# A change to a kernel

A Trainium2 kernel in raw Bass. Each change is traced through the code before it is run; then its result is given, and at the end why.

## The inputs

From the reference program:

~~~python
D_MODEL = 1024
BATCH = 1
SEQ = 512
DEPTH = 1
CTX_LEN = 256
GRID_W = 64
MIX_WIDTH = 2 * D_MODEL
SSD_DINNER = MIX_WIDTH // 2
SSD_HEADDIM = 64
SSD_HEADS = SSD_DINNER // SSD_HEADDIM
SSD_GROUPS = 2
SSD_STATE = 64
SSD_CHUNK = 128
SSD_CONV_CH = SSD_DINNER + 2 * SSD_GROUPS * SSD_STATE
GDN_WIDTH = MIX_WIDTH - SSD_DINNER
GDN_HEADDIM = 128
GDN_HEADS = GDN_WIDTH // GDN_HEADDIM
GDN_CHUNK = 64
GDN_CONV_CH = 3 * GDN_WIDTH
CONV_K = 5
N_DIR = 2
D_FF = 4 * D_MODEL
EPS = 1e-6
IN_SIZES = (SSD_DINNER, SSD_CONV_CH, N_DIR * SSD_HEADS, GDN_CONV_CH, GDN_WIDTH, N_DIR * GDN_HEADS, N_DIR * GDN_HEADS)
IN_DIM = sum(IN_SIZES)
_first_inputs = first_inputs
_narrow_inputs = first_inputs
DEPTH_2 = 2
MLA_HEADS = 8
QK_NOPE_DIM = 64
QK_ROPE_DIM = 32
V_HEAD_DIM = 64
Q_LORA_RANK = 384
KV_LORA_RANK = 256
ROPE_THETA = 10000.0
Q_BLOCK = 128
MLA_WIDTH = MLA_HEADS * V_HEAD_DIM
POOL_WINDOWS = (2, 4, 8, 16)
POOL_GROUP_DIM = 64
SG_HEADS = 4
SG_HEAD_DIM = 64
SG_CHUNK = 128
def setup_inputs(seed=0):
    out = dict(first_inputs(seed))
    for name, value in second_inputs(seed + 1).items():
        if name != "x":
            out[name + "_2"] = value
    return out
def setup_inputs(seed=0):
    import zlib
    import numpy as np
    out = dict(_drawn_inputs(seed))
    spreads = {}
    factors = {'ssd_D': 8.0,
     'mix_norm_2': 8.0,
     'q_norm_2': 8.0,
     'kv_norm_2': 8.0,
     'w_uq_2': 6.133,
     'pool_scale_2': 8.0,
     'sg_norm_2': 8.0,
     'b_s_2': 8.0,
     'ffn_norm_2': 7.516}
    for name, (base, spread) in spreads.items():
        noise = np.random.default_rng([zlib.crc32(name.encode()), seed]).standard_normal(out[name].shape)
        drawn = base * np.exp(spread * noise) if base else spread * noise
        out[name] = __import__('jax').numpy.asarray(drawn.astype(out[name].dtype))
    for name, factor in factors.items():
        out[name] = (out[name] * factor).astype(out[name].dtype)
    return out
~~~

## The kernel

This version passes the check below. Parts that the changes do not touch are left out, as marked.

~~~python
import numpy as np
from contextlib import ExitStack
import concourse.bass as bass
from concourse import mybir
F32, F32R, BF16, I32 = mybir.dt.float32, mybir.dt.float32r, mybir.dt.bfloat16, mybir.dt.int32
ACT = mybir.ActivationFunctionType
ALU = mybir.AluOpType
AX = mybir.AxisListType
P = 128
D = 1024
KB = D // P
CTX, LAT = 256, 512
# ... lines 13 to 24 left out
MH, MN = 8, 64
NEG = -1e30
CONVW = 2 + CTX + 2 + (LAT // ROW) * (ROW + 2)
def jobs():
# ... lines 29 to 31 left out
    for l in range(2):
        out += [(f"win{l}", 8, 12, 1), (f"uk{l}", 8, 1, 1), (f"uv{l}", 8, 1, 1), (f"uq{l}", 6, 4, 1),
# ... lines 34 to 38 left out
JOBS = jobs()
# ... lines 40 to 42 left out
        self.u0 = sum(j[2] for j in JOBS[:i])
        self.b0 = sum(j[2] // j[3] for j in JOBS[:i] if not j[0].startswith("uv"))
        self.next_kc = JOBS[i + 1][1] if i + 1 < len(JOBS) else None
JOB = {j[0]: Job(i) for i, j in enumerate(JOBS)}
# ... lines 47 to 78 left out
def layout(x, c, ctx, c_ctx, w_mod, b_mod, norm1_g, w_in, ssd_conv_w, ssd_conv_b, ssd_dt_bias, ssd_A_log,
# ... lines 80 to 107 left out
    for l in range(2):
# ... lines 109 to 112 left out
        cols = np.concatenate([np.concatenate([96 * h + 64 + r(16), 96 * h + 80 + r(16), 96 * h + 80 + r(16),
                                               96 * h + 64 + r(16), 96 * h + r(64)]) for h in range(MH)])
        def joined(w, n):
            return np.ascontiguousarray(w.reshape(-1, n, P, w.shape[2]).transpose(0, 2, 1, 3).reshape(-1, P, n * w.shape[2]))
        stream[f"uq{l}"] = joined(units(np.asarray(w_uq_2)[l], cols), 2)
        wk = np.asarray(w_ukv_2)[l]
        stream[f"uk{l}"] = joined(units(wk, np.concatenate([128 * h + r(64) for h in range(MH)])), 4)
        stream[f"uv{l}"] = joined(wk[:, np.concatenate([128 * h + 64 + r(64) for h in range(MH)])].reshape(2, P, 512), 2)
# ... lines 121 to 164 left out
        if self.per is not None and name in self.per:
# ... lines 166 to 182 left out
def build_kernel(nc, a, out):
    ctx = ExitStack()
    with ctx:
        base = 16512
        tensors = {}
        def at(name, kb, shape, dt=F32):
            tensors[name] = nc.alloc_sbuf_tensor_at(name, [shape[0], int(np.prod(shape[1:]))], dt, offset=base + int(kb * 1024))
            return tensors[name]
# ... lines 191 to 194 left out
        bank = [ctx.enter_context(nc.psum_tensor(f"bank{i}", [P, 512], F32)) for i in range(8)]
        raw = [at(f"raw{s}", 4 * s, (P, 1024)) for s in range(2)]
        whi = [at(f"whi{s}", 8 + 4 * s, (P, 1024), F32R) for s in range(2)]
        wlo = [at(f"wlo{s}", 16 + 4 * s, (P, 1024), F32R) for s in range(2)]
# ... lines 199 to 261 left out
        hi_ready, lo_ready, unit_done, out_taken = (sem(n) for n in ("hi_ready", "lo_ready", "unit_done", "out_taken"))
# ... lines 263 to 294 left out
        def pe_products(pe, need, u, k, out, rhi, rlo, kc, cols, start=True, stop=True, each=None):
            pe.wait_ge(hi_ready, u + 1)
            pe.wait_ge(lo_ready, u + 1)
            for s in range(kc):
                if each is not None:
                    need(each)
                w_hi, w_lo = whi[k][:, s * P:(s + 1) * P], wlo[k][:, s * P:(s + 1) * P]
# ... lines 302 to 304 left out
            mm.then_inc(unit_done, 1)
        def split_hi(act, u, k, kc):
            act.wait_ge(raw_loaded[k], 16 * (u // 2 + 1) if isinstance(u, int) else u * 8 + (16 - 8 * k))
            if not isinstance(u, int) or u >= 2:
                act.wait_ge(unit_done, u - 1)
            act.activation(whi[k][:, 0:kc * P], raw[k][:, 0:kc * P], ACT.Identity).then_inc(hi_ready, 1)
        def split_lo(dve, u, k, kc):
            dve.wait_ge(hi_ready, u + 1)
            if not isinstance(u, int) or u >= 2:
                dve.wait_ge(unit_done, u - 1)
            dve.tensor_tensor(wlo[k][:, 0:kc * P], raw[k][:, 0:kc * P], whi[k][:, 0:kc * P].bitcast(F32),
# ... lines 316 to 341 left out
        C, DB0, S, KD, PM, DT0, DT1, VN, QE, QKD, VB = ([at(f"{n}{q}", kb + 2 * q, (P, 512)) for q in range(4)] for n, kb in (
            ("C", 0), ("DB", 8), ("S", 36), ("KD", 52), ("PM", 140), ("DU", 148), ("DT1", 156), ("VN", 164), ("QE", 172),
            ("QKD", 180), ("VB", 188)))
# ... lines 345 to 406 left out
            return src.rearrange("p d c h -> p c d h"), gparts[:, a].rearrange("p (c d h) -> p c d h", c=c[1] - c[0], d=2)
        def rowcol(i, n=1):
            return ex(rowsel[:, i:i + 1], P)
        def ex(ap, n):
            return ap.broadcast_to((P, n))
        def b4(ap, n=4):
            return ap.unsqueeze(1).broadcast_to((P, n, ap.shape[1]))
        def h4(t, n=4):
            return t.rearrange("p (h t) -> p h t", h=n)
        def scal4(ap, w):
            return ap.unsqueeze(2).broadcast_to((P, ap.shape[1], w))
        rsy = [at(f"rsy{g}", 203.125 + 2 * g, (P, LAT)) for g in range(2)]
        ynb = [at(f"ynb{s}", kb, (P, 4 * LAT)) for s, kb in enumerate((44, 52))]
        yshi, yslo = at("yshi", 60, (P, KB * LAT), F32R), at("yslo", 140, (P, KB * LAT), F32R)
        yghi, yglo = at("yghi", 124, (P, KB * LAT), F32R), at("yglo", 164, (P, KB * LAT), F32R)
        gate = at("gate", 100, (P, KB * LAT))
        sqo, tmo, rso = ([at(f"{n}{s}", kb + 2 * s, (P, LAT)) for s in range(2)] for n, kb in (("sqo", 36), ("tmo", 40), ("rso", 52)))
        xr = at("xr", 180, (P, KB * LAT))
        bhi, blo = at("bhi", 36, (P, KB * LAT), F32R), at("blo", 52, (P, KB * LAT), F32R)
        ahi, alo = at("ahi", 68, (P, KB * LAT), F32R), at("alo", 84, (P, KB * LAT), F32R)
        sqr = [at(f"sqr{s}", 100 + 2 * s, (P, LAT)) for s in range(2)]
        rsx, rskv = at("rsx", 104, (P, LAT)), at("rskv", 106, (P, LAT))
        tt = [at(f"tt{s}", 108 + 2 * s, (P, LAT)) for s in range(2)]
        rt = [at(f"rt{s}", 112 + 2 * s, (P, LAT)) for s in range(2)]
        pf = at("pf", 116, (P, 12 * LAT))
        vts = at("vts", 116, (P, 8 * P))
        chi, clo = at("chi", 140, (P, 5 * LAT), F32R), at("clo", 150, (P, 5 * LAT), F32R)
        vh = at("vh", 160, (P, 4 * LAT))
# ... lines 435 to 441 stand in the diff
        rope = at("rope", 196, (P, LAT))
        cntb = at("cntb", 198, (P, 2 * LAT))
        bsb = at("bsb", 202, (P, 2 * P))
        wpb = at("wpb", 203, (P, P))
        smal = at("smal", 203.5, (P, 9))
        rkt, lnt = at("rkt", 203.625, (P, 4)), at("lnt", 203.6875, (P, 4))
        lnb = at("lnb", 203.75, (P, LAT))
        accx = at("accx", 205.75, (P, LAT))
        fm = at("fm", 35.25, (P, 8))
        qh, kh = at("qh", 68, (P, MH * LAT)), at("kh", 84, (P, MH * LAT))
        px = [at(f"px{s}", kb, (P, 528)) for s, kb in enumerate((36, 38.0625, 40.125, 52, 54.0625))]
        accq, acckv = at("accq", 56.25, (P, LAT)), at("acckv", 60, (P, LAT))
        vsq = [at(f"vsq{s}", 62 + 2 * s, (P, LAT)) for s in range(2)]
        posb = at("posb", 140, (64, LAT), I32)
        ra, rb = (at(n, k, (64, LAT)) for n, k in (("ra", 142), ("rb", 144)))
        block_names = ("q_ready", "q_used", "t_ready", "t_hi", "t_lo", "back_loaded", "xr_loaded", "v_ready", "tab_loaded",
                  "rope_step", "rope_sin", "a_hi", "xsq_ready", "sq_added", "gln", "grs_ready",
                  "rb_ready", "c_hi",
                  "vt_copied", "u_gelu", "qk_ln",
                  "qk_rs", "uv_taken", "kr_copied",
                  "fin_pool", "out_stored")
        (q_ready, q_used, t_ready, t_hi, t_lo, back_loaded, xr_loaded, v_ready, tab_loaded,
         rope_step, rope_sin, a_hi, xsq_ready, sq_added, gln, grs_ready,
         rb_ready, c_hi,
         vt_copied, u_gelu, qk_ln,
         qk_rs, uv_taken, kr_copied,
         fin_pool, out_stored) = (sem(n) for n in block_names)
        s2_full, mx_ready, e_ready, pn_ready, tp_full, pt_ready, pv_done, pd_ready, pw_full, relu_ready, f_hi, f_lo, silu_ready, v_sq, v_sum_full, v_ln, v_rs, gv_ready, vt_full, ws_full, mix_t, mix_lo, qk_sum_full, uk_full, uq_full, kr_ready, ray_ready, tm_ready, fin_dve, gsum_full, c_lo, a_lo, taken, v_gelu, mix_hi, ra_ready = (
            gram_full, at_ready, dec_ready, kd_ready, gb_full, nv_ready, dr_full, zeroed, e5_full, pm_ready, cum_taken, gp_ready, row_parts, qsq_ready, qsum_full, ksq_ready, rk_ready, s_ready, ks_full, o_full, o_added, r_ready, s_full, ktm_full, egb_full, qe_ready, d64_ready, dt64_ready, dt_ready, p5_full, inv_done[0], inv_done[1], inv_done[2], y_taken, l_ready, sc_copied)
        s2_full_0, mx_ready_0, e_ready_0, pn_ready_0, tp_full_0, pt_ready_0, pv_done_0, pd_ready_0, pw_full_0, relu_ready_0, f_hi_0, f_lo_0, silu_ready_0, v_sq_0, v_sum_full_0, v_ln_0, v_rs_0, gv_ready_0, vt_full_0, ws_full_0, mix_t_0, mix_lo_0, qk_sum_full_0, uk_full_0, uq_full_0, kr_ready_0, ray_ready_0, tm_ready_0, fin_dve_0, gsum_full_0, c_lo_0, a_lo_0, taken_0, v_gelu_0, mix_hi_0, ra_ready_0 = (
            12, 24, 24, 20, 24, 24, 24, 8, 24, 48, 3, 2, 11, 8, 8, 8, 3, 20, 20, 16, 16, 20, 20, 20, 16, 16, 24, 24, 24, 24, 65, 65, 65, 8, 32, 4)
        def blk(t, b, n=1):
# ... lines 474 to 479 stand in the diff
        def ffn_jobs(l):
            return [(JOB[f"gu{l}{j}"], JOB[f"dn{l}{j}"]) for j in range(3)]
        width = [kc for _, kc, n, _ in JOBS for _ in range(n)]
        def next_width(u):
            return width[u + 2] if u + 2 < len(width) else None
        outs = [("wout", 8)] + [(f"{n}{j}", 8) for j in range(4) for n in ("up", "down")]
        for l in range(2):
            outs += [(f"win{l}", 12), (f"uk{l}", 4), (f"uq{l}", 8), (f"wo{l}", 8)]
            for j in range(3):
                outs += [(f"gu{l}{j}", JOB[f"gu{l}{j}"].n), (f"dn{l}{j}", 8)]
        first_out, _o = {}, 0
        for n, k in outs:
            first_out[n] = _o
            _o += k
        GROUP = {"wout": 0, "down3": 1, "wo0": 2, "dn02": 3, "wo1": 4, "dn12": 5}
        ring = {}
        for gr in range(6):
            for b in range(1, KB):
                for w in ("x", "y") if gr == 1 else ("x",):
                    ring[w, gr, b] = len(ring)
            if gr in (1, 3):
                for i in (1, 2, 4):
                    ring["c", gr // 2, i] = len(ring)
        def f_up(j, b):
            return 8 * j + b
        def f_gu(l, j, i):
            return 32 + 22 * l + 8 * j + i
# ... lines 507 to 509 left out
        def _(sp_):
# ... lines 511 to 520 left out
            def stream(job):
# ... lines 522 to 529 left out
                if True:
                    for j in range(job.n):
# ... lines 532 to 535 left out
                        for m in late_mods(j):
                            if m == 16:
                                sp_.wait_ge(lo_out, 2 * KB)
                            elif m >= 20:
# ... lines 540 to 545 left out
            stream(JOB["qkvx"])
            def zg_load(b):
                u = JOB["zg"].u0 + b
# ... lines 549 to 596 left out
            tail = [(job, j) for job in (JOB[j[0]] for j in JOBS[2:]) for j in range(job.n)]
# ... lines 598 to 624 left out
            def load_scores(t, q):
                if t > NCTX:
                    sp_.wait_ge(o_full, 4 * (t - NCTX - 1) + q + 1)
                elif q == 0:
# ... lines 629 to 639 left out
            after_zg = JOB["wout"].u0
# ... lines 641 to 646 left out
            sp_.wait_ge(unit_done, after_zg)
# ... lines 648 to 710 left out
        def _(pe):
# ... lines 712 to 734 left out
            job = JOB["qkvx"]
# ... lines 736 to 765 left out
            def block_products(u, s):
# ... lines 767 to 771 left out
                w_hi, w_lo = whi[k][:, s * P:(s + 1) * P], wlo[k][:, s * P:(s + 1) * P]
# ... lines 773 to 778 left out
            for s in range(KB):
                pe.wait_ge(lo_out, 2 * (s + 1))
                for u in range(2):
                    mm = block_products(u, s)
                    if s == KB - 1:
                        mm.then_inc(unit_done, 1)
            for u in range(2, job.n):
# ... lines 786 to 788 left out
                mm.then_inc(unit_done, 1)
# ... lines 790 to 850 left out
            def zg_half(b, half):
                u, k = JOB["zg"].u0 + b, b % 2
# ... lines 853 to 859 left out
                for s in range(4 * half, 4 * half + 4):
                    w_hi, w_lo = whi[k][:, s * P:(s + 1) * P], wlo[k][:, s * P:(s + 1) * P]
# ... lines 862 to 864 left out
                if half == 1:
                    mm.then_inc(unit_done, 1)
# ... lines 867 to 995 left out
            def key_rows(t, q):
                if t:
                    pe.wait_ge(s_ready, 4 * (t - 1) + q + 1)
                elif q < 2:
# ... lines 1000 to 1088 left out
            def passes(out, w_hi, w_lo, x_hi, x_lo, start, stop):
                pe.matmul(out, w_hi, x_hi, start=start, stop=False)
                pe.matmul(out, w_hi, x_lo, start=False, stop=False)
                return pe.matmul(out, w_lo, x_hi, start=False, stop=stop)
            def unit(u, o, hi, lo, order, ready=None, start=True, stop=True):
                k, dst = u % 2, bank[o % 2][:, :]
                pe.wait_ge(lo_ready, u + 1)
                if start and o >= 2:
                    pe.wait_ge(taken, taken_0 + o - 1)
                for n, s in enumerate(order):
# ... lines 1099 to 1101 left out
                    mm = passes(dst, whi[k][:, c], wlo[k][:, c], blk(hi, s), blk(lo, s), start and n == 0,
                                stop and n == len(order) - 1)
                mm.then_inc(unit_done, 1)
# ... lines 1105 to 1116 left out
            job = JOB["wout"]
            for k, (b, e) in enumerate(WOUT):
# ... lines 1119 to 1124 left out
                for s in range(KB):
                    if k == 0:
                        pe.wait_ge(t_lo, s + 1)
                    elif k == 6:
# ... lines 1129 to 1131 left out
                    mm = passes(dst, whi[u % 2][:, c], wlo[u % 2][:, c], blk(hi, s), blk(lo, s), e == 0 and s == 0,
                                e == 1 and s == KB - 1)
                mm.then_inc(unit_done, 1)
# ... lines 1135 to 1139 left out
            for j, (up, down) in enumerate(mlp_jobs()):
                for b in range(KB):
                    unit(up.u0 + b, first_out[up.name] + b, ahi, alo, blocks, (lambda s: (a_lo, a_lo_0 + s + 1)) if j + b == 0 else None)
                for b in range(KB):
                    unit(down.u0 + b, first_out[down.name] + b, bhi, blo, blocks, (lambda s: (f_lo, f_lo_0 + f_up(j, s) + 1)) if b == 0 else None)
            for l in range(2):
                g = 1 + 2 * l
                job, o = JOB[f"win{l}"], first_out[f"win{l}"]
                for i in range(12):
                    unit(job.u0 + i, o + i, ahi, alo, blocks, (lambda s: (a_lo, a_lo_0 + 8 * g + s + 1)) if i == 0 else None)
                    if i == 0:
                        if l == 0:
                            group_sum(g, accy, bank[6])
                        group_sum(g, accx, bank[7]).then_inc(gsum_full, 1)
                    elif i == 6:
# ... lines 1155 to 1161 left out
                    elif i == 7:
# ... lines 1163 to 1166 left out
                    elif i == 10:
# ... lines 1168 to 1172 left out
                                                  const("ident"))
                            mm.then_inc(vt_full, 1)
                u, o = JOB[f"uk{l}"].u0, first_out[f"uk{l}"]
                pe.wait_ge(lo_ready, u + 1)
                pe.wait_ge(c_lo, c_lo_0 + 5 * l + 5)
                for b in range(4):
                    pe.wait_ge(taken, taken_0 + o + b - 1)
                    for s in range(2):
                        c = slice((2 * b + s) * P, (2 * b + s + 1) * P)
                        mm = passes(bank[(o + b) % 2][:, :], whi[u % 2][:, c], wlo[u % 2][:, c], blk(chi, 3 + s), blk(clo, 3 + s), s == 0, s == 1)
                    mm.then_inc(unit_done if b == 3 else uk_full, 1)
                pe.wait_ge(vt_copied, 2 * l + 2)
                pe.wait_ge(tab_loaded, 32 + 48 * (l + 1))
                for b in range(2):
                    for e in range(2):
                        for c in range(4):
                            x = 2 * b + e
                            mm = pe.matmul(bank[2 + b][64 * e:64 * e + 64, c * P:(c + 1) * P],
                                           vts[:, (4 * b + c) * P + 64 * e:(4 * b + c) * P + 64 * e + 64], wsb[:, x * P:(x + 1) * P],
                                           start=True, stop=True)
                    mm.then_inc(ws_full, 1)
                u = JOB[f"uv{l}"].u0
                pe.wait_ge(lo_ready, u + 1)
                for t in range(4):
                    for s in range(2):
                        x = slice((3 + s) * LAT + t * P, (3 + s) * LAT + (t + 1) * P)
                        c = slice(s * LAT, (s + 1) * LAT)
                        pe.matmul(bank[4 + t][:, :], chi[:, x], whi[u % 2][:, c], start=(s == 0), stop=False)
# ... lines 1201 to 1233 stand in the diff
                        for e in range(2):
                            h = 2 * hp + e
                            mm = pe.matmul(bank[4 + hp % 2][64 * e:64 * e + 64, qb * P:(qb + 1) * P],
                                           vh[:, kb_ * LAT + h * 64:kb_ * LAT + (h + 1) * 64], pt[e][:, kb_ * P:(kb_ + 1) * P],
                                           start=(kb_ == 0), stop=(kb_ == 3))
                            if kb_ == 3:
# ... lines 1240 to 1245 stand in the diff
                        r = slice(64 * e, 64 * e + 64)
                        mm = pe.matmul(bank[7][r, :], wpb[r, b * 64:(b + 1) * 64], px[b][r, 0:LAT], start=True, stop=True)
                    mm.then_inc(pw_full, 1)
                scores(0)
                scores(1)
                for m in range(n_att):
                    if m + 2 < n_att:
                        scores(m + 2)
                    pe.wait_ge(pn_ready, pn_ready_0 + m0 + m + 1)
                    if m == 0:
                        pe.wait_ge(mix_lo, mix_lo_0 + 8 * l + 2)
                        pe.wait_ge(uv_taken, l + 1)
                    elif m >= 2:
                        pe.wait_ge(pt_ready, pt_ready_0 + m0 + m - 1)
                    for kb_ in range(4):
                        mm = pe.transpose(bank[(3, 6)[m % 2]][:, kb_ * P:(kb_ + 1) * P], eb[m % 3][:, kb_ * P:(kb_ + 1) * P], const("ident"))
                    mm.then_inc(tp_full, 1)
                    if m >= 2 and m % 2 == 0:
# ... lines 1264 to 1269 stand in the diff
                for b in range(KB):
                    unit(job.u0 + b, o + b, bhi, blo, tuple(place), (lambda s: (mix_lo, mix_lo_0 + 8 * l + place[s])) if b == 0 else None)
                g = 2 + 2 * l
                for j, (gu, dn) in enumerate(ffn_jobs(l)):
                    for b in range(gu.n):
                        unit(gu.u0 + b, first_out[gu.name] + b, ahi, alo, blocks, (lambda s: (a_lo, a_lo_0 + 8 * g + s + 1)) if j + b == 0 else None)
                        if j + b == 0:
                            group_sum(g, accx, bank[7]).then_inc(gsum_full, 1)
                    for b in range(KB):
                        unit(dn.u0 + b, first_out[dn.name] + b, bhi, blo, range(dn.kc),
                             (lambda s: (f_lo, f_lo_0 + f_gu(l, j, s) + 1)) if b == 0 else None)
            group_sum(5, accx, bank[7]).then_inc(gsum_full, 1)
        @block.scalar
        def _(act):
            need = Need(act)
            act.wait_ge(c_loaded, 16)
            for v in range(2):
                act.activation(c_rows[:, v * D:(v + 1) * D], c_rows[:, v * D:(v + 1) * D], ACT.Silu).then_inc(c_ready, 1)
            need(const_loaded, 32)
            need(x_loaded, 16)
            for b in range(KB):
                if b >= 2:
                    act.wait_ge(sq_used, b - 1)
                act.activation(sq[b % 2][:, :], v3(xt, KB)[:, b, :], ACT.Square).then_inc(sq_ready, 1)
            act.wait_ge(sq_used, KB)
            for bk, lo, hi in ((bank[5], 0, CTX), (bank[4], CTX, TOK)):
                act.activation(root[:, lo:hi], bk[:, 0:hi - lo], ACT.Ln, bias=EPS, scale=1.0 / D).then_inc(root_ready, 1)
            act.wait_ge(root_ready, 2)
            act.activation(rstd[:, :], root[:, :], ACT.Exp, scale=-0.5).then_inc(root_ready, 1)
            job = JOB["qkvx"]
# ... lines 1300 to 1309 left out
            def silu(u):
# ... lines 1311 to 1316 left out
                elif u < 24:
                    dst = sil
                elif u == 24:
# ... lines 1320 to 1347 left out
            for u in range(job.n + 2):
                if u < job.n:
                    act.wait_ge(unit_done, u + 1)
# ... lines 1351 to 1422 left out
            def query_square(h):
                if h == 0:
                    act.wait_ge(st_full, 10)
                elif h >= 2:
# ... lines 1427 to 1435 left out
            job = JOB["zg"]
            act.wait_ge(v_stored, 16)
            act.wait_ge(sil_ready, conv_ops(34))
            for b in range(16):
# ... lines 1440 to 1443 left out
                act.wait_ge(unit_done, b + job.u0 + 1)
# ... lines 1445 to 1505 left out
            def split(u):
                if next_width(u) is not None:
                    act.wait_ge(raw_loaded[u % 2], 16 * (u // 2 + 2))
                    act.wait_ge(unit_done, u + 1)
                    act.activation(whi[u % 2][:, 0:width[u + 2] * P], raw[u % 2][:, 0:width[u + 2] * P], ACT.Identity).then_inc(hi_ready, 1)
            def load_values(t, q):
# ... lines 1512 to 1514 left out
                elif t > 1:
# ... lines 1516 to 1543 left out
            split(JOB["wout"].u0 - 2)
            split(JOB["wout"].u0 - 1)
# ... lines 1546 to 1562 left out
            def stream_block(name, b):
                g = GROUP[name]
                act.wait_ge(taken, taken_0 + first_out[name] + b + 1)
# ... lines 1566 to 1568 left out
                if g == 1:
                    square(("y", g, b), blk(xr, b), accy, vc("final1", b, 1))
# ... lines 1571 to 1575 left out
            u0 = JOB["wout"].u0
# ... lines 1577 to 1594 left out
            split(u0)
            for h in range(GH):
# ... lines 1597 to 1601 left out
                if h % 2:
                    split(u0 + (h + 1) // 2)
            head_hi(GH - 1)
            for k in range(5, 16):
                split(u0 + k)
# ... lines 1607 to 1615 left out
            for j, (up, down) in enumerate(mlp_jobs()):
                for b in range(KB):
                    u, o = up.u0 + b, first_out[up.name] + b
                    split(u)
                    act.wait_ge(unit_done, u + 1)
                    act.activation(rt[b % 2][:, :], bank[o % 2][:, :], ACT.Relu).then_inc(relu_ready, 1)
                    act.wait_ge(taken, taken_0 + o + 1)
                    act.activation(blk(bhi, b), tt[b % 2][:, :], ACT.Identity).then_inc(f_hi, 1)
                for b in range(KB):
                    split(down.u0 + b)
# ... lines 1626 to 1630 left out
            for l in range(2):
# ... lines 1632 to 1635 left out
                job, o = JOB[f"win{l}"], first_out[f"win{l}"]
                for i in range(12):
                    split(job.u0 + i)
                    if i == 0:
                        group_rs(gr)
                        if l == 0:
# ... lines 1642 to 1644 left out
                            act.activation(rb0[:, :], lnb[:, :], ACT.Exp, scale=-0.5).then_inc(rb_ready, 1)
                    if i < 5:
                        act.wait_ge(taken, taken_0 + o + i + 1)
                        w = vc(f"qn{l}", i, 1) if i < 3 else vc(f"kvn{l}", i - 3, 1)
                        act.activation(blk(chi, i), blk(pf, i), ACT.Identity, scale=w).then_inc(c_hi, 1)
                        square(("c", l, i), blk(pf, i), accq if i < 3 else acckv)
                    elif i < 7:
                        b = i - 5
                        act.wait_ge(taken, taken_0 + o + i + 1)
# ... lines 1654 to 1656 left out
                    elif i == 8:
                        act.wait_ge(qk_sum_full, qk_sum_full_0 + l + 1)
                        act.activation(lnb[:, :], bank[6][:, :], ACT.Ln, bias=EPS, scale=1.0 / KVR)
                        act.activation(lnq[:, :], bank[7][:, :], ACT.Ln, bias=EPS, scale=1.0 / QR)
                        act.activation(lnt[:, :], bank[5][:, 0:4], ACT.Ln, bias=EPS, scale=1.0 / KVR).then_inc(qk_ln, 1)
                        act.wait_ge(qk_ln, l + 1)
                        act.activation(rskv[:, :], lnb[:, :], ACT.Exp, scale=-0.5)
                        act.activation(rq[:, :], lnq[:, :], ACT.Exp, scale=-0.5)
                        act.activation(rkt[:, :], lnt[:, :], ACT.Exp, scale=-0.5).then_inc(qk_rs, 1)
                        act.wait_ge(v_sum_full, v_sum_full_0 + l + 1)
                        act.wait_ge(qk_rs, l + 1)
                        for b, t in enumerate((lnb, lnq)):
                            act.activation(t[:, :], bank[2 + b][:, :], ACT.Ln, bias=EPS, scale=1.0 / 64).then_inc(v_ln, 1)
                        for b, t in enumerate((lnb, lnq)):
                            act.wait_ge(v_ln, v_ln_0 + 2 * l + b + 1)
                            act.activation(rv[b][:, :], t[:, :], ACT.Exp, scale=-0.5).then_inc(v_rs, 1)
                    elif i >= 10:
                        act.wait_ge(taken, taken_0 + o + i + 1)
                        act.activation(blk(pf, i), blk(pf, i), ACT.Gelu_apprx_tanh).then_inc(u_gelu, 1)
                for b in range(2):
                    act.wait_ge(vt_full, vt_full_0 + 2 * l + b + 1)
                    act.activation(vts[:, 4 * b * P:4 * (b + 1) * P], bank[4 + b][:, :], ACT.Identity).then_inc(vt_copied, 1)
                split(JOB[f"uk{l}"].u0)
                for b in range(2):
                    act.wait_ge(mix_t, mix_t_0 + 2 * l + b + 1)
                    act.activation(blk(bhi, 6 + b), rt[b][:, :], ACT.Identity).then_inc(mix_hi, 1)
                u = JOB[f"uv{l}"].u0
                split(u)
                act.wait_ge(unit_done, u + 1)
# ... lines 1686 to 1693 stand in the diff
                    act.wait_ge(tp_full, tp_full_0 + m0 + m + 1)
                    if m0 + m >= 2:
                        act.wait_ge(pv_done, pv_done_0 + m0 + m - 1)
                    act.activation(pt[m % 2][:, :], bank[(3, 6)[m % 2]][:, :], ACT.Identity).then_inc(pt_ready, 1)
                def out_hi(m):
                    act.wait_ge(pv_done, pv_done_0 + m0 + m + 1)
                    hp = m // 8
                    act.activation(blk(bhi, hp), bank[4 + hp % 2][:, :], ACT.Identity).then_inc(mix_hi, 1)
                def pooled_hi(b):
                    act.wait_ge(pw_full, pw_full_0 + 2 * l + b + 1)
                    act.activation(blk(bhi, 4 + b), bank[7][:, :], ACT.Identity, scale=vc(f"psc{l}", b, 1)).then_inc(mix_hi, 1)
                for m in range(n_att):
                    act.wait_ge(mx_ready, mx_ready_0 + m0 + m + 1)
                    if m >= 3:
                        act.wait_ge(tp_full, tp_full_0 + m0 + m - 2)
                    act.activation(eb[m % 3][:, :], bank[m % 3][:, :], ACT.Exp, bias=smal[:, m % 3:m % 3 + 1],
                                   accum_out=smal[:, 3 + m % 3:4 + m % 3]).then_inc(e_ready, 1)
                    if m >= 2:
# ... lines 1712 to 1717 stand in the diff
                copy_pt(n_att - 1)
                out_hi(n_att - 1)
                for b in range(KB):
                    split(JOB[f"wo{l}"].u0 + b)
                    stream_block(f"wo{l}", b)
                for j, (gu, dn) in enumerate(ffn_jobs(l)):
                    for b in range(gu.n):
                        o = first_out[gu.name] + b
                        split(gu.u0 + b)
                        if j + b == 0:
                            group_rs(2 + 2 * l)
                        act.wait_ge(taken, taken_0 + o + 1)
                        if b % 2 == 0:
                            act.activation(rt[1][:, :], rt[0][:, :], ACT.Silu).then_inc(silu_ready, 1)
                        else:
                            act.activation(blk(bhi, b // 2), tt[1][:, :], ACT.Identity).then_inc(f_hi, 1)
                    for b in range(KB):
                        split(dn.u0 + b)
                        if j == 2:
                            stream_block(dn.name, b)
            group_rs(5)
        @block.vector
        def _(dve):
            need = Need(dve)
            marked = [0]
            def after(ins):
                marked[0] += 1
                ins.then_inc(dve_done, 1)
# ... lines 1746 to 1804 left out
            job = JOB["qkvx"]
# ... lines 1806 to 1901 left out
            def inverse_steps(n):
# ... lines 1903 to 1909 left out
                elif n == 16:
# ... lines 1911 to 1936 left out
            def state_scaled(n):
# ... lines 1938 to 1940 left out
                elif n >= 2:
# ... lines 1942 to 1958 left out
            job = JOB["zg"]
# ... lines 1960 to 2020 left out
            dve.wait_ge(unit_done, JOB["wout"].u0)
# ... lines 2022 to 2091 left out
            def split(u):
                if next_width(u) is not None:
                    dve.wait_ge(hi_ready, u + 3)
                    dve.tensor_tensor(wlo[u % 2][:, 0:width[u + 2] * P], raw[u % 2][:, 0:width[u + 2] * P],
                                      whi[u % 2][:, 0:width[u + 2] * P].bitcast(F32), ALU.subtract).then_inc(lo_ready, 1)
            key_rows(0, 0)
            key_rows(0, 1)
            for t in range(NCH):
# ... lines 2100 to 2109 left out
                else:
                    split(JOB["wout"].u0 - 2)
                    split(JOB["wout"].u0 - 1)
# ... lines 2113 to 2149 left out
            def residual(name, b, u, scale=None, bk=None):
                o, g = first_out[name] + b, GROUP.get(name)
                bk = bk or bank[o % 2]
                dve.wait_ge(unit_done, u + 1)
                if scale is None:
                    dve.tensor_tensor(blk(xr, b), bk[:, :], blk(xr, b), ALU.add).then_inc(taken, 1)
                else:
                    dve.scalar_tensor_tensor(out=blk(xr, b), in0=bk[:, :], scalar=scale, in1=blk(xr, b), op0=ALU.mult,
                                             op1=ALU.add).then_inc(taken, 1)
                split(u)
# ... lines 2160 to 2163 left out
            u0 = JOB["wout"].u0
            for h in range(4):
                gated(h)
            split(u0)
            for h in range(4, GH):
                gated(h)
            for h in range(GH):
# ... lines 2171 to 2173 left out
                if h % 2:
                    split(u0 + (h + 1) // 2)
            head_lo(GH - 1)
            split(u0 + 5)
# ... lines 2178 to 2181 left out
            for b in range(6, KB):
                split(u0 + 2 * b)
# ... lines 2184 to 2202 left out
            def rope_part(n):
# ... lines 2204 to 2208 left out
                elif n == 1:
                    after(dve.tensor_scalar(ra[:, :], rb[:, :], 1.0 / two_pi, None, ALU.mult))
                    after(dve.tensor_copy(posb[:, :], ra[:, :]))
                elif n == 2:
                    after(dve.tensor_copy(ra[:, :], posb[:, :]))
                    reduced(c1)
                elif n == 3:
                    reduced(c2)
                    reduced(c3)
                elif n == 4:
                    after(dve.tensor_scalar(rb[:, :], rb[:, :], vc("freq", 1, 1)[0:64], None, ALU.add))
                    after(dve.tensor_scalar(ra[:, :], rb[:, :], float(np.pi), -two_pi, ALU.is_gt, ALU.mult))
                elif n == 5:
                    after(dve.tensor_tensor(rb[:, :], rb[:, :], ra[:, :], ALU.add))
                    after(dve.tensor_scalar(ra[:, :], rb[:, :], -float(np.pi), two_pi, ALU.is_lt, ALU.mult))
                elif n == 6:
                    after(dve.tensor_tensor(rb[:, :], rb[:, :], ra[:, :], ALU.add))
                    dve.tensor_scalar(ra[:, :], rb[:, :], 3.1415925, -3.1415925, ALU.min, ALU.max).then_inc(rope_step, 1)
            for j, (up, down) in enumerate(mlp_jobs()):
                for b in range(KB):
                    u, o, f = up.u0 + b, first_out[up.name] + b, f_up(j, b)
# ... lines 2230 to 2232 left out
                    dve.scalar_tensor_tensor(out=tt[b % 2][:, :], in0=bank[o % 2][:, :], scalar=0.0, in1=rt[b % 2][:, :], op0=ALU.max,
                                             op1=ALU.mult).then_inc(taken, 1)
                    split(u)
                    dve.wait_ge(f_hi, f_hi_0 + f + 1)
                    dve.tensor_tensor(blk(blo, b), tt[b % 2][:, :], blk(bhi, b).bitcast(F32), ALU.subtract).then_inc(f_lo, 1)
                for b in range(KB):
# ... lines 2239 to 2241 left out
                    elif j == 1 and b == 6:
                        need(rope_sin)
                        after(dve.tensor_scalar(rope[0:64, :], rb[:, :], vc("freq", 2, 1)[0:64], None, ALU.mult))
            for l in range(2):
                gr = 1 + 2 * l
                job, o = JOB[f"win{l}"], first_out[f"win{l}"]
                rs = rb0 if l == 0 else rsx
                for i in range(12):
                    u = job.u0 + i
                    if i == 0:
                        split(u)
                        if l == 0:
# ... lines 2254 to 2257 left out
                            dve.tensor_tensor(rb0[:, :], rb0[:, :], rsx[:, :], ALU.mult).then_inc(grs_ready, 1)
                        dve.wait_ge(grs_ready, gr + 1)
                    dve.wait_ge(unit_done, u + 1)
                    n = 64 if i == 7 else P
                    dve.tensor_tensor(blk(pf, i)[0:n, :], bank[(o + i) % 2][0:n, :], rs[0:n, :], ALU.mult).then_inc(taken, 1)
                    if i:
                        split(u)
                    if i < 5:
                        w = vc(f"qn{l}", i, 1) if i < 3 else vc(f"kvn{l}", i - 3, 1)
                        dve.wait_ge(c_hi, 5 * l + i + 1)
                        dve.scalar_tensor_tensor(out=blk(clo, i), in0=blk(pf, i), scalar=w, in1=blk(chi, i).bitcast(F32), op0=ALU.mult,
# ... lines 2269 to 2274 left out
                    if i == 7:
                        dve.wait_ge(taken, taken_0 + o + i + 1)
                        after(dve.tensor_tensor(rt[0][0:32, :], blk(pf, 7)[32:64, :], rope[32:64, :], ALU.mult))
                        after(dve.tensor_tensor(rt[1][0:32, :], blk(pf, 7)[0:32, :], rope[0:32, :], ALU.mult))
                        dve.tensor_tensor(tt[0][0:32, :], rt[0][0:32, :], rt[1][0:32, :], ALU.add)
                        dve.tensor_tensor(tt[0][32:64, :], rt[0][0:32, :], rt[1][0:32, :], ALU.add).then_inc(kr_ready, 1)
                    if i == 9:
                        dve.wait_ge(qk_rs, l + 1)
                        after(dve.scalar_tensor_tensor(out=ropeq[:, :], in0=rope[:, :], scalar=QS, in1=rq[:, :], op0=ALU.mult, op1=ALU.mult))
                        for b in range(2):
                            dve.wait_ge(v_rs, v_rs_0 + 2 * l + b + 1)
                            dve.scalar_tensor_tensor(out=blk(pf, 5 + b), in0=blk(pf, 5 + b), scalar=vc(f"sgn{l}", b, 1), in1=rv[b][:, :],
                                                     op0=ALU.mult, op1=ALU.mult).then_inc(gv_ready, 1)
                u, o = JOB[f"uk{l}"].u0, first_out[f"uk{l}"]
                for b in range(4):
                    if b < 3:
                        dve.wait_ge(uk_full, uk_full_0 + 3 * l + b + 1)
                    else:
                        dve.wait_ge(unit_done, u + 1)
                    bk = bank[(o + b) % 2]
                    dve.tensor_tensor(blk(kh, 2 * b)[64:P, :], bk[0:64, :], rskv[0:64, :], ALU.mult)
                    dve.tensor_tensor(blk(kh, 2 * b + 1)[64:P, :], bk[64:P, :], rskv[64:P, :], ALU.mult).then_inc(taken, 1)
                split(u)
                dve.wait_ge(tab_loaded, 32 + 48 * (l + 1))
                dve.wait_ge(u_gelu, 2 * l + 2)
                for b in range(2):
                    dve.wait_ge(ws_full, ws_full_0 + 2 * l + b + 1)
                    after(dve.tensor_tensor(h4(rt[b][:, :]), h4(bank[2 + b][:, :]), b4(bsb[:, b * P:(b + 1) * P]), ALU.add))
                    dve.tensor_tensor(rt[b][:, :], rt[b][:, :], blk(pf, 10 + b), ALU.mult).then_inc(mix_t, 1)
                split(JOB[f"uv{l}"].u0)
# ... lines 2305 to 2320 stand in the diff
                    dve.wait_ge(s2_full, s2_full_0 + m0 + m + 1)
                    dve.tensor_reduce(smal[:, m % 3:m % 3 + 1], bank[m % 3][:, :], AX.X, ALU.max, negate=True).then_inc(mx_ready, 1)
                maxima(0)
                maxima(1)
                for m in range(n_att):
                    dve.wait_ge(e_ready, e_ready_0 + m0 + m + 1)
                    after(dve.reciprocal(smal[:, 6 + m % 3:7 + m % 3], smal[:, 3 + m % 3:4 + m % 3]))
# ... lines 2328 to 2333 stand in the diff
                        dve.scalar_tensor_tensor(out=blk(blo, 4 + b), in0=bank[7][:, :], scalar=vc(f"psc{l}", b, 1),
                                                 in1=blk(bhi, 4 + b).bitcast(F32), op0=ALU.mult, op1=ALU.subtract).then_inc(mix_lo, 1)
                    if (m >= 4 and (m - 4) % 8 == 7) or m == n_att - 1:
                        hp = m // 8 - 1 if m < n_att - 1 else 3
                        dve.wait_ge(mix_hi, mix_hi_0 + 8 * l + 4 + hp + 1)
                        dve.tensor_tensor(blk(blo, hp), bank[4 + hp % 2][:, :], blk(bhi, hp).bitcast(F32), ALU.subtract).then_inc(mix_lo, 1)
                for b in range(KB):
                    residual(f"wo{l}", b, JOB[f"wo{l}"].u0 + b)
                for j, (gu, dn) in enumerate(ffn_jobs(l)):
                    for b in range(gu.n):
                        u, o, f = gu.u0 + b, first_out[gu.name] + b, f_gu(l, j, b // 2)
                        if j + b == 0:
                            split(u)
                            dve.wait_ge(grs_ready, 3 + 2 * l)
                        dve.wait_ge(unit_done, u + 1)
                        if b % 2 == 0:
                            dve.tensor_tensor(rt[0][:, :], bank[o % 2][:, :], rsx[:, :], ALU.mult).then_inc(taken, 1)
                            if j + b:
                                split(u)
                            dve.wait_ge(silu_ready, silu_ready_0 + f - 31)
                            after(dve.tensor_tensor(tt[0][:, :], rt[1][:, :], rsx[:, :], ALU.mult))
                        else:
                            dve.tensor_tensor(tt[1][:, :], tt[0][:, :], bank[o % 2][:, :], ALU.mult).then_inc(taken, 1)
                            split(u)
                            dve.wait_ge(f_hi, f_hi_0 + f + 1)
                            dve.tensor_tensor(blk(blo, b // 2), tt[1][:, :], blk(bhi, b // 2).bitcast(F32), ALU.subtract).then_inc(f_lo, 1)
                    for b in range(KB):
                        residual(dn.name, b, dn.u0 + b)
                        if dn.name == "dn12":
                            dve.wait_ge(taken, taken_0 + first_out["dn12"] + b + 1)
# ... lines 2364 to 2370 left out
        def _(pool):
# ... lines 2372 to 2380 left out
            pool.wait_ge(unit_done, JOB["wout"].u0)
            pool.wait_ge(lo_ready, JOB["wout"].u0)
# ... lines 2383 to 2411 left out
            def group(g):
                for b in range(1, KB):
                    add(("x", g, b), accx)
                    if g == 1:
                        add(("y", g, b), accy)
# ... lines 2417 to 2422 left out
            for l in range(2):
                group(1 + 2 * l)
                o = first_out[f"win{l}"]
                x, y0, y1 = px[2], px[3], px[4]
                pool.wait_ge(taken, taken_0 + o + 1)
# ... lines 2428 to 2432 left out
                pool.wait_ge(unit_done, JOB[f"uk{l}"].u0)
                pool.tensor_copy(kh[0:64, :].rearrange("p (h t) -> p h t", h=MH),
                                 tt[0][0:64, :].unsqueeze(1).broadcast_to((64, MH, LAT))).then_inc(kr_copied, 1)
# ... lines 2436 to 2465 left out
~~~

## The check

Each version is built for the chip and then run in the instruction-level simulator with its race detector on. The run must end, and the outputs must be finite and agree with the reference within bounds. A version can fail by a data race, a semaphore race, a deadlock, NaN or inf, wrong values, a read of memory that it has not written, or a refusal by the build. The simulator fills memory that was never written with NaN and refuses most reads of bytes that still belong to an earlier tile.

## Change 1, to the kernel above

~~~diff
--- before.py
+++ after.py
@@ -435,7 +435,7 @@
         lnq = at("lnq", 160, (P, LAT))
         rv = [at(f"rv{s}", 164 + 2 * s, (P, LAT)) for s in range(2)]
         eb = [at(f"eb{s}", 168 + 2 * s, (P, LAT)) for s in range(3)]
-        rb0, accy, ropeq = at("rb0", 168, (P, LAT)), at("accy", 170, (P, LAT)), at("ropeq", 172, (P, LAT))
+        rb0, accy, ropeq = at("rb0", 168, (P, LAT)), at("accy", 170, (P, LAT)), at("ropeq", 203.75, (P, LAT))
         pt = [at(f"pt{s}", 174 + 2 * s, (P, LAT)) for s in range(2)]
         rq = at("rq", 174, (P, LAT))
         wsb = at("wsb", 178, (P, 4 * P))
@@ -474,6 +474,9 @@
             return t[:, b * LAT:(b + n) * LAT] if isinstance(b, int) else t[:, bass.ds(b * LAT, n * LAT)]
         def pcol(t, b):
             return t[:, b:b + 1] if isinstance(b, int) else t[:, bass.ds(b, 1)]
+        QUERY_AT = {0: 2, 1: 3, 9: 4, 11: 5, 13: 6, 15: 7}
+        def query_bank(h):
+            return bank[(0, 1, 7, 5, 7, 7, 7, 7)[h]]
         QS = 1.0 / float(np.sqrt(np.float32(MN + RD)))
         def mlp_jobs():
             return [(JOB[f"up{j}"], JOB[f"down{j}"]) for j in range(4)]
@@ -1201,33 +1204,44 @@
                         pe.matmul(bank[4 + t][:, :], chi[:, x], wlo[u % 2][:, c], start=False, stop=False)
                         mm = pe.matmul(bank[4 + t][:, :], clo[:, x], whi[u % 2][:, c], start=False, stop=(s == 1))
                 mm.then_inc(unit_done, 1)
-                job, o = JOB[f"uq{l}"], first_out[f"uq{l}"]
-                for h in range(MH):
-                    u, e = job.u0 + h // 2, h % 2
+                def query_head(h):
+                    o = first_out[f"uq{l}"]
+                    u, e = JOB[f"uq{l}"].u0 + h // 2, h % 2
                     if e == 0:
                         pe.wait_ge(lo_ready, u + 1)
-                    pe.wait_ge(taken, taken_0 + o + h - 1)
+                    if h < 2:
+                        pe.wait_ge(taken, taken_0 + o + h - 1)
+                    elif h < 4:
+                        pe.wait_ge(uv_taken, l + 1)
+                    elif h == 4:
+                        pe.wait_ge(mix_lo, mix_lo_0 + 8 * l + 4)
+                    else:
+                        pe.wait_ge(taken, taken_0 + o + h)
                     for s in range(3):
                         c = slice((3 * e + s) * P, (3 * e + s + 1) * P)
-                        mm = passes(bank[(o + h) % 2][:, :], whi[u % 2][:, c], wlo[u % 2][:, c], blk(chi, s), blk(clo, s), s == 0, s == 2)
+                        mm = passes(query_bank(h)[:, :], whi[u % 2][:, c], wlo[u % 2][:, c], blk(chi, s), blk(clo, s), s == 0, s == 2)
                     mm.then_inc(unit_done if e else uq_full, 1)
+                query_head(0)
+                query_head(1)
                 n_att = 4 * MH
                 m0 = n_att * l
                 def scores(m):
                     h, qb = 2 * (m // 8) + m % 2, m % 8 // 2
                     if m == 0:
                         pe.wait_ge(kr_copied, l + 1)
-                    if m < 2:
-                        pe.wait_ge(taken, taken_0 + first_out[f"uq{l}"] + 7 + m)
-                    elif m == 2:
+                    if m % 8 < 2:
+                        pe.wait_ge(taken, taken_0 + first_out[f"uq{l}"] + h + 1)
+                    if m == 2:
                         pe.wait_ge(mix_lo, mix_lo_0 + 8 * l + 1)
-                    else:
+                    elif m > 2:
                         pe.wait_ge(e_ready, e_ready_0 + m0 + m - 2)
                     pe.matmul(bank[m % 3][:, :], qh[:, h * LAT + qb * P:h * LAT + (qb + 1) * P], blk(kh, h), start=True,
                               stop=True).then_inc(s2_full, 1)
                 def attend_pair(m):
                     hp, qb = m // 8, m % 8 // 2
                     pe.wait_ge(pt_ready, pt_ready_0 + m0 + m + 2)
+                    if m == 8:
+                        pe.wait_ge(taken, taken_0 + first_out[f"uq{l}"] + 4)
                     if m % 8 == 0 and m >= 16:
                         pe.wait_ge(mix_lo, mix_lo_0 + 8 * l + 4 + m // 8 - 1)
                     for kb_ in range(4):
@@ -1240,6 +1254,8 @@
                                 mm.then_inc(pv_done, 1)
                 def pooled(b):
                     pe.wait_ge(pd_ready, pd_ready_0 + 2 * l + b + 1)
+                    if b == 0:
+                        pe.wait_ge(taken, taken_0 + first_out[f"uq{l}"] + 3)
                     if b == 1:
                         pe.wait_ge(mix_lo, mix_lo_0 + 8 * l + 3)
                     for e in range(2):
@@ -1264,6 +1280,8 @@
                         attend_pair(m - 2)
                     if m in (3, 6):
                         pooled(m // 4)
+                    if m in QUERY_AT:
+                        query_head(QUERY_AT[m])
                 attend_pair(n_att - 2)
                 job, o = JOB[f"wo{l}"], first_out[f"wo{l}"]
                 place = {6: 1, 7: 2, 4: 3, 5: 4, 0: 5, 1: 6, 2: 7, 3: 8}
@@ -1686,8 +1704,7 @@
                 for t in range(4):
                     ins = act.activation(blk(vh, t), bank[4 + t][:, :], ACT.Identity, scale=rkt[:, t:t + 1])
                 ins.then_inc(uv_taken, 1)
-                for i in range(4):
-                    split(JOB[f"uq{l}"].u0 + i)
+                split(JOB[f"uq{l}"].u0)
                 n_att = 4 * MH
                 m0 = n_att * l
                 def copy_pt(m):
@@ -1712,6 +1729,8 @@
                         copy_pt(m - 2)
                     if m in (5, 8):
                         pooled_hi(m // 6)
+                    if m in (3, 13, 17):
+                        split(JOB[f"uq{l}"].u0 + {3: 1, 13: 2, 17: 3}[m])
                     if m >= 3 and (m - 3) % 8 == 7:
                         out_hi(m - 3)
                 copy_pt(n_att - 2)
@@ -2305,16 +2324,15 @@
                 for b in range(2):
                     dve.wait_ge(mix_hi, mix_hi_0 + 8 * l + b + 1)
                     dve.tensor_tensor(blk(blo, 6 + b), rt[b][:, :], blk(bhi, 6 + b).bitcast(F32), ALU.subtract).then_inc(mix_lo, 1)
-                job, o = JOB[f"uq{l}"], first_out[f"uq{l}"]
-                for h in range(MH):
-                    u = job.u0 + h // 2
+                def query_taken(h):
                     if h % 2 == 0:
                         dve.wait_ge(uq_full, uq_full_0 + 4 * l + h // 2 + 1)
                     else:
-                        dve.wait_ge(unit_done, u + 1)
-                    dve.tensor_tensor(blk(qh, h), bank[(o + h) % 2][:, :], ropeq[:, :], ALU.mult).then_inc(taken, 1)
-                    if h % 2:
-                        split(u)
+                        dve.wait_ge(unit_done, JOB[f"uq{l}"].u0 + h // 2 + 1)
+                    dve.tensor_tensor(blk(qh, h), query_bank(h)[:, :], ropeq[:, :], ALU.mult).then_inc(taken, 1)
+                query_taken(0)
+                query_taken(1)
+                split(JOB[f"uq{l}"].u0)
                 n_att = 4 * MH
                 m0 = n_att * l
                 def maxima(m):
@@ -2328,6 +2346,10 @@
                     dve.tensor_scalar(eb[m % 3][:, :], eb[m % 3][:, :], smal[:, 6 + m % 3:7 + m % 3], None, ALU.mult).then_inc(pn_ready, 1)
                     if m + 2 < n_att:
                         maxima(m + 2)
+                    if m - 1 in QUERY_AT:
+                        query_taken(QUERY_AT[m - 1])
+                    if m in (4, 14, 18):
+                        split(JOB[f"uq{l}"].u0 + {4: 1, 14: 2, 18: 3}[m])
                     if m in (5, 8):
                         b = m // 6
                         dve.wait_ge(mix_hi, mix_hi_0 + 8 * l + 2 + b + 1)
~~~

### Trace

1. Hunks in order.
 - `ropeq` moves from 172 to 203.75 KiB, the address of `lnb`; 2 KiB each.
 - `QUERY_AT` and `query_bank` are new: heads 0..7 use banks 0,1,7,5,7,7,7,7.
 - PE: the eight-head loop becomes `query_head`, with new waits on `taken`, `uv_taken` and `mix_lo`; heads 0,1 precede the attention. `scores` waits on `taken` at `m % 8 < 2`; `attend_pair(8)` and `pooled(0)` gain `taken` waits; heads 2..7 come at the ends of trips 0,1,9,11,13,15.
 - ACT: one `split` before the loop, the others at m = 3, 13, 17.
 - DVE: `query_taken`; heads 0,1 first, the others at m = 1,2,10,12,14,16; splits before the loop and at m = 4, 14, 18.

2. Address of `ropeq`. The old place 172..174 is `eb[2]`; the new one is exactly `lnb`, ending where `accx` begins at 205.75. `smal`, `rkt` and `lnt` end below 203.75. Is `lnb` still in use when DVE writes `ropeq`? DVE at i == 9 waits `qk_rs, l + 1`, but ACT writes `lnb` again after that wait (`Ln` of bank 2) and reads it for `rv[0]`. By `qk_rs` alone this would be unordered.

3. Other waits before that write. At i == 9 DVE first runs `if i: split(u)` with u = u0+9, and that does `dve.wait_ge(hi_ready, u + 3)`. Count u0+12 includes unit u0+11, whose hi part is written by ACT's `split(u0 + 9)`. In ACT's loop `split(job.u0 + i)` heads trip 9, so it is issued after all of trip 8, both `rv` exponentials included. The Trainium skill's PSUM page calls ScalarE's queue strict FIFO, with engine-attached updates firing on completion; one engine's activations complete in order here, as the kernel also assumes where one `qk_ln` covers three. The `lnb` accesses are therefore done before `ropeq` is written.

4. Later `lnb` use. `ropeq` is last read by `query_taken(7)` at m = 16. The body of `group_rs` is left out; its next call is in the ffn, behind `split(gu.u0)`, which needs gu's first unit, hence the wo residuals that DVE issues after m = 16. The RAW on `ropeq` itself is covered by `after`. For l = 1, the trip-8 writes of `lnb` lie beyond that layer's chain. No overlap there.

5. Parity of old banks. wout 8, mlp 64, win 12, uk 4 give uq0 at 88, even; per layer 32 plus even ffn counts keep uq1 even. Heads 0,1 thus keep banks 0,1, with the same waits: o−1 (uk block 2 taken, bank 0) and o (block 3, bank 1).

6. Heads 2,3 on PE. Banks 7 and 5 last held uv products; `uv_taken, l + 1` says ACT copied banks 4..7. Head 2 at the end of m=0 needs `lo_ready` for unit uq+1, produced by DVE `split(uv)`, before the loop. DVE takes head 2 at m=1 (`uq_full` 4l+2) and head 3 at m=2 (`unit_done` uq+2). PE reaches both heads without needing those takes.

7. Bank 7 against pooling. `pooled(0)` at m=3 waits taken o+3, meaning head 2 has left. `pooled(1)` at m=6 waits mix_lo 3. Head 4 at m=9 waits mix_lo 8l+4: two from blocks 6,7, one each from pooled at DVE m = 5 and 8. The next increment, from hp=0, comes at m=11. The blo write for pooled 1 waits on mix_hi, so ACT's read is also done. Heads 5,6,7 wait taken o+5, o+6, o+7, each the preceding head's evacuation. Bank 7 is serial.

8. Bank 5 against PV. Pairs 8..14 use `bank[4 + 1]`; `attend_pair(8)` waits taken o+4, which is head 3. Banks 3 and 6 serve transposes, 0..2 scores; no query head enters those inside the loop. `scores(0)` and `scores(1)` wait o+1 and o+2, clearing banks 0 and 1; m=2 keeps mix_lo, m>2 keeps e_ready.

9. Are qh values ready? `scores(8)` is issued at PE m=6 and waits o+3; `scores(9)` waits o+4. `scores(16)` at PE m=14 waits o+5, head 4 taken at DVE m=10. `scores(17)` waits o+6, `scores(24)` o+7, `scores(25)` o+8. Every later qb of a head follows on the same PE queue.

10. Deadlock, weights. ACT's first `split` waits unit_done uq+1 (head 1) and gives unit uq+2, wanted by head 4. Split(uq+1) at m=3 waits head 3 from PE m=1 and gives uq+3, wanted by head 6 at m=13. Split(uq+2) at m=13 waits head 5 from PE m=11; split(uq+3) at m=17 waits head 7 from PE m=15. Each DVE split follows one trip later. Four splits per engine as before, ending with wo's first two units. The printed `unit_done` waits protect the reused whi and wlo slots. The SP loading waits are left out.

11. Deadlock, attention. PE m=10 `attend_pair(8)` needs pt copy 9, made at ACT m=11, which needs mx 11 from DVE m=9 and scores(11) from PE m=9. DVE m=10 needs scores(12) from the head of PE m=10, then head 4 from PE m=9. PE m=11 needs pn 11 and taken o+5. ACT m=13 stops for head 5 only after its exp and copy of 11. PE m=15 head 7 needs taken o+7 from DVE m=14, which needs head 6 from PE m=13; the DVE m=14 split needs ACT m=13. PE m=16 pair 14 needs copy 15 at ACT m=17, issued ahead of that trip's split. Could a cycle close? Every dependency points to an earlier trip or an earlier line.

12. Live operands. chi blocks 0..2 (140..146) and clo (150..156) are not covered by eb (168..174), pt (174..178), vh (160..168), px, bhi or blo. qh 68..84 meets none of these either. Names `o` and `job` are rebound before wo on PE and are not needed by ACT or DVE after removal. Multiplying a PSUM bank with SBUF `ropeq` is one PSUM input, legal on VectorE.

13. Weighing. The riskiest access is `ropeq` over `lnb`, closed by `hi_ready, u + 3` in trip 9's split; next is head 4 in bank 7, closed by mix_lo 8l+4. No fault stands in printed lines; the unseen SP waits leave some doubt. The forecast is a pass.

Verdict before the run: it passes the check (chance of passing: 86 in 100).

### Result

The version passed the check. It also gave the right result on a Trainium2 chip.

## Why change 1 passed

A near version failed with a data race:

~~~text
RaceCondition: Single-core race (core 0)
READ(ropeq_267) without proper synchronization with prior op WRITE(eb2_264) which is Activation instruction #1022, but this READ is only synchronized with Activation instructions through #1021.
Prior Instruction I-15898 : ACT Activation wait:S[at_ready]>=27 out=[dt.float32@eb2_264_set:[[512, 128], [1, 512]], dt.float32@smal_276_set+5:[[9, 128], [1, 1]]] in=[dt.float32@bank2_set:[[512, 128], [1, 512]], dt.float32@smal_276_set+2:[[9, 128], [1, 1]], 1, 0] func=ActivationFunctionType.Exp  update:S[dec_ready]++1
[cut]
~~~

From that version to this one:

~~~diff
--- before.py
+++ after.py
@@ -436,5 +436,5 @@
         rv = [at(f"rv{s}", 164 + 2 * s, (P, LAT)) for s in range(2)]
         eb = [at(f"eb{s}", 168 + 2 * s, (P, LAT)) for s in range(3)]
-        rb0, accy, ropeq = at("rb0", 168, (P, LAT)), at("accy", 170, (P, LAT)), at("ropeq", 172, (P, LAT))
+        rb0, accy, ropeq = at("rb0", 168, (P, LAT)), at("accy", 170, (P, LAT)), at("ropeq", 203.75, (P, LAT))
         pt = [at(f"pt{s}", 174 + 2 * s, (P, LAT)) for s in range(2)]
         rq = at("rq", 174, (P, LAT))
~~~

The rule that decides it comes from the code's addresses and the checker's message: a buffer that is still read must not share bytes with one that is being written. `eb` is three 2 KiB buffers from 168, so `eb[2]` fills 172 to 174, the old place of `ropeq`. That was harmless while all eight heads were evacuated before the attention: the `Exp` into `eb[2]` waited on maxima issued after the last read of `ropeq`. Now `query_taken` runs inside the loop, up to m = 16.

The near version shows the clash. The `Exp` waits `at_ready` (here `mx_ready`) at 27 = 24 + 2 + 1 and reads `bank2`, so it is trip m = 2 of layer 0. DVE issues `maxima(2)` in trip 0, so that `Exp` is free while trip 1 runs `query_taken(2)`, the only reader that fits: heads 0 and 1 are read before `maxima(0)`, and head 3's read follows the trip-2 `e_ready` wait. The only line that differs is `at("ropeq", 203.75, ...)`.

The new place is `lnb`'s. DVE writes `ropeq` at i == 9 after `split(u)`, whose `dve.wait_ge(hi_ready, u + 3)` asks for u0 + 12. ACT's `split(u0 + 9)` supplies that, behind all of trip 8's `lnb` uses. `ropeq` ends at 205.75, where `accx` starts.

The trace in hindsight. Steps 2 and 3 decided it for the new address: `qk_rs` alone would not order the second `Ln` into `lnb`, and `hi_ready` at u0 + 12 does. Step 2 noted that 172 to 174 is `eb[2]`, but no step said that reads inside the loop would clash there, which is what the near version's run shows.

Step 11 is false in "Every dependency points to an earlier trip or an earlier line": by its own count, PE trip 10's `attend_pair(8)` needs the copy made in ACT trip 11, and PE trip 16 needs ACT trip 17. No cycle follows, since those ACT trips need only earlier work.

Step 4 rested on the left-out body of `group_rs`, and step 10 on left-out SP waits. The pass settles both for the simulator, and the chip's result was right.

To carry over. When a change moves reads of a buffer into a later loop, check its bytes against every buffer written in that loop. If the buffer is moved, find the wait that orders its first write behind the last use of the new place.
